# A change to a kernel

A Trainium2 kernel in Tile. Each change is traced through the code before it is run; then its result is given, and at the end why.

## The inputs

From the reference program:

~~~python
D_MODEL = 1024
BATCH = 1
SEQ = 512
DEPTH = 2
GRID_W = 64
PLE_DIM = 256
N_EVEN = (DEPTH + 1) // 2
N_ODD = DEPTH // 2
EPS = 1e-6
RWKV_HEADS = 8
RWKV_HEAD_DIM = 64
RWKV_WIDTH = RWKV_HEADS * RWKV_HEAD_DIM
DECAY_RANK = 64
ICLR_RANK = 64
GATE_RANK = 128
RWKV_SHIFT_COLS = 3 * RWKV_WIDTH + DECAY_RANK + ICLR_RANK
RWKV_COLS = RWKV_SHIFT_COLS + GATE_RANK
RWKV_GN_EPS = 64e-5
HYENA_WIDTH = D_MODEL - RWKV_WIDTH
HYENA_COLS = 3 * HYENA_WIDTH
SHORT_CONV = 3
FILTER_EMB = 17
FILTER_HIDDEN = 64
DECAY_MIN = math.log(1e-2) / 1.5
DECAY_MAX = math.log(1e-2) / 0.3
IN_COLS = RWKV_COLS + HYENA_COLS
NA_HEADS = 16
NA_HEAD_DIM = D_MODEL // NA_HEADS
NA_WIN_ROWS_MAX = 8
NA_WIN_COLS = 16
D_FF = 2816
FFN_CONV = 3
HEAD_DIM = 64
MIX_WIDTH = D_MODEL
N_HEADS_DIL = (MIX_WIDTH // 2) // HEAD_DIM
DIL_CONFIGS = ((128, 1), (512, 4), (2048, 16))
N_HEADS_MLA = (MIX_WIDTH // 2) // HEAD_DIM
MLA_NOPE = HEAD_DIM
MLA_ROPE = HEAD_DIM // 2
MLA_V = HEAD_DIM
Q_LORA = D_MODEL // 4
def setup_inputs(seed=0):
    out = dict(first_inputs(seed))
    for name, value in second_inputs(seed + 1).items():
        if name != "x":
            out[name + "_2"] = value
    return out
def setup_inputs(seed=0):
    import zlib
    import numpy as np
    out = dict(_drawn_inputs(seed))
    spreads = {}
    factors = {'rwkv_w_up': 4.985,
     'rwkv_a0': 4.795,
     'rwkv_k_k': 8.0,
     'rwkv_k_a': 8.0,
     'rwkv_ln_w': 8.0,
     'rwkv_ln_b': 8.0,
     'hy_f_freq': 3.183,
     'na_norm': 8.0,
     'na_q_g': 8.0,
     'na_k_g': 8.0,
     'na_rpb': 6.662,
     'ffn_norm': 3.646,
     'ffn_conv_b': 3.58,
     'ple_norm': 8.0,
     'b_mod_2': 4.707,
     'g_norm_mix_2': 8.0,
     'g_q_dil_2': 8.0,
     'g_k_dil_2': 8.0,
     'g_cq_2': 8.0,
     'w_q_up_2': 3.897,
     'g_ckv_2': 8.0,
     'g_q_nope_2': 23.927,
     'g_q_rope_2': 28.118,
     'g_k_nope_2': 28.326,
     'g_k_rope_2': 26.398,
     'g_norm_mlp_2': 7.566}
    for name, (base, spread) in spreads.items():
        noise = np.random.default_rng([zlib.crc32(name.encode()), seed]).standard_normal(out[name].shape)
        drawn = base * np.exp(spread * noise) if base else spread * noise
        out[name] = jnp.asarray(drawn.astype(out[name].dtype))
    for name, factor in factors.items():
        out[name] = (out[name] * factor).astype(out[name].dtype)
    return out
~~~

## The kernel

This version passes the check below. Parts that the changes do not touch are left out, as marked.

~~~python
import math
from contextlib import ExitStack, contextmanager
import numpy as np
import concourse.bass as bass
import concourse.tile as tile
from concourse import mybir
F32 = mybir.dt.float32
F32R = mybir.dt.float32r
I32 = mybir.dt.int32
AF = mybir.ActivationFunctionType
ALU = mybir.AluOpType
AX = mybir.AxisListType
PSUM = bass.MemoryType.PSUM
P = 128
D = 1024
S = 512
NKD = D // P
DFF = 2816
EPS = 1e-6
# ... lines 20 to 24 left out
        self.cols, self.at = [], {}
# ... lines 26 to 28 left out
        self.at[name] = len(self.cols)
# ... lines 30 to 32 left out
def layout(inp):
# ... lines 34 to 49 left out
    out["na_qk"] = tiles_of(w[:, : 2 * D])
    out["na_v"] = np.ascontiguousarray(
        w[:, 2 * D :].reshape(NKD, P, 2, 512).transpose(2, 0, 1, 3).reshape(16, P, 1, 512)
# ... lines 53 to 55 left out
    vec.add("na_qg", np.tile(a["na_q_g"][0], 2))
    vec.add("na_kg", np.tile(a["na_k_g"][0], 2))
    out["rpb"] = np.ascontiguousarray(np.pad(a["na_rpb"][0].transpose(0, 2, 1), ((0, 0), (8, 8), (0, 0))))
    mask = []
    for c0, k0, n in ((0, 0, 24), (16, 8, 32), (48, 40, 24)):
# ... lines 61 to 63 left out
        mask.append(np.repeat(np.repeat(np.where(ok, 0, -1e30), 8, 0), 8, 1))
# ... lines 65 to 67 left out
    for i in range(2):
# ... lines 69 to 77 left out
        out[f"in_r{i}"] = np.ascontiguousarray(
            np.concatenate([rope, rope[:, sw]], axis=1).reshape(NKD, P, 64).transpose(1, 0, 2)[None]
        )
        out[f"in_v{i}"] = np.ascontiguousarray(w[:, 1024:1536].reshape(NKD, P, 1, 512))
        u = a["w_q_up_2"][i].reshape(256, 8, 96)
        out[f"q_up{i}"] = tiles_of(
# ... lines 84 to 86 left out
        out[f"kn_up{i}"] = tiles_of(np.ascontiguousarray(u[..., :64].reshape(P, 512)))
# ... lines 88 to 96 left out
        vec.add(f"gqr{i}", np.tile(g, 4))
        vec.add(f"gqs{i}", np.tile(g[sw], 4))
# ... lines 99 to 108 left out
    rows = [([2 * j + (p >= 64) for p in range(P)], 64) for j in range(8)]
    rows += [([16] * P, 256), ([17] * P, 128), ([18 if p < 64 else -1 for p in range(P)], 32)]
    rows += [([16 + 4 * j + p // 32 for p in range(P)], 32) for j in range(2)]
    sel = np.zeros((P, len(rows), 32), np.float32)
    cast = np.zeros((64, len(rows), P), np.float32)
    for j, (r, cnt) in enumerate(rows):
# ... lines 115 to 122 left out
    return out, vec.at
def mix_layout(a, out, vec):
# ... lines 125 to 148 left out
    for d, (inc, exc, mid) in enumerate(((i <= j, i < j, i < 32), (i >= j, i > j, i >= 32))):
        for c in (slice(0, 64), slice(64, P)):
# ... lines 151 to 158 left out
    lev.append([m.T for m in lev[0]])
# ... lines 160 to 168 left out
    out["hy_feats"] = np.ascontiguousarray(np.concatenate([t, np.cos(ang64), -np.sin(ang64)], 1).T.astype(f32))
    lo, hi = math.log(1e-2) / 1.5, math.log(1e-2) / 0.3
    deltas = np.abs(np.linspace(lo, hi, 512, dtype=f32))
    decay = np.exp((-t * deltas).astype(np.float64)).astype(f32)
    out["hy_decay"] = np.ascontiguousarray(decay.reshape(4, P, 512).transpose(1, 0, 2))
    n, f = np.arange(S)[:, None], np.arange(S)[None, :]
    th = 2 * math.pi * ((n * f) % (2 * S)) / (2 * S)
    fc, fs = np.cos(th), -np.sin(th)
    fs[:, 0] = (-1.0) ** np.arange(S)
    out["dft_c"], out["dft_s"] = tiles_of(fc.astype(f32)), tiles_of(fs.astype(f32))
# ... lines 179 to 184 stand in the diff
        self.bg = []
        pool = lambda name, **k: ctx.enter_context(tc.tile_pool(name=name, bufs=1, **k))
        self.const = pool("const")
        self.wp = pool("wp")
        self.xp = pool("xp")
        self.dram = pool("dram", space=bass.MemoryType.DRAM)
        nc = self.nc
        self.vecs = self.const.tile([P, ins["vecs"].shape[1]], F32, name="vecs")
# ... lines 193 to 197 left out
        self.weng = nc.gpsimd
# ... lines 199 to 201 left out
    def make_x(self):
        pool = self.ctx.enter_context(self.tc.tile_pool(name="x", bufs=1, side="right"))
        self.x = [pool.tile([P, S], F32, name=f"xr{k}") for k in range(NKD)]
    def load(self):
        self.make_x()
        for k in range(NKD):
            self.nc.scalar.dma_start(self.x[k], self.ins["xT"][:, k])
    def v(self, name, i=0):
        c = self.at[name] + i
        return self.vecs[:, c : c + 1]
# ... lines 212 to 214 left out
    def tmp(self):
        return self.xp.tile([P, S], F32, name="tmp", bufs=3)
    @contextmanager
    def banks(self, **n):
        with self.tc.tile_pool(name="ps", bufs=1, space=PSUM) as self.ps:
            self.nb = n
            yield
    def psum(self, kind="g"):
        return self.ps.tile([P, S], F32, name=f"ps_{kind}", tag=f"ps_{kind}", bufs=self.nb[kind])
    def tick(self, n=1):
        for _ in range(n):
            for g in list(self.bg):
                if next(g, self) is self:
                    self.bg.remove(g)
    def split_weights(self, wd, m, k0, k1):
        nc = self.nc
        n = k1 - k0
        shape = [P, n, wd.shape[3]]
        raw = self.wp.tile(shape, F32, name="raw", tag="raw", bufs=3)
        nc.sync.dma_start(raw, wd[m, :, k0:k1])
        h = self.wp.tile(shape, F32R, name="wh", tag="wh", bufs=self.nw)
        l = self.wp.tile(shape, F32R, name="wl", tag="wl", bufs=self.nw)
        nc.scalar.activation(h, raw, AF.Copy)
        self.weng.tensor_sub(l, raw, h.bitcast(F32))
        return h, l
    def split(self, h, l, src, eng=None):
        nc = self.nc
        nc.scalar.activation(h, src, AF.Copy)
        (eng or nc.vector).tensor_sub(l, src, h.bitcast(F32))
    def mm3(self, out, wh, wl, xh, xl, first, last):
        nc = self.nc
        nc.tensor.matmul(out, wh, xh, start=first, stop=False)
        nc.tensor.matmul(out, wh, xl, start=False, stop=False)
        nc.tensor.matmul(out, wl, xh, start=False, stop=last)
    def gemm(self, wd, ms, xs, evac, k0=0, k1=None, lead=0, tick=1):
        k1 = wd.shape[2] if k1 is None else k1
        ms = list(ms)
        groups = ([ms[:lead]] if lead else []) + [[m] for m in ms[lead:]]
        for g in groups:
            pss = [self.psum() for m in g]
            for c in range(k0, k1, 4):
                n = min(4, k1 - c)
                ws = [self.split_weights(wd, m, c, c + n) for m in g]
                for i in range(n):
                    k = c - k0 + i
                    xh, xl = xs[k]
                    for (h, l), o in zip(ws, pss):
                        self.mm3(o[: wd.shape[3]], h[:, i], l[:, i], xh, xl, k == 0, k == k1 - k0 - 1)
            for m, o in zip(g, pss):
                evac(m, o)
                self.tick(tick)
    def rsqrt(self, out, v, scale, eps, pool, tag, ty=None, op=ALU.add):
        nc = self.nc
        t, y = ty or [pool.tile(list(out.shape), F32, name=f"rs_{c}{tag}", bufs=2) for c in "ty"]
        nc.vector.tensor_scalar(t, v, scale, eps, ALU.mult, op)
        nc.scalar.activation(y, t, AF.Abs_reciprocal_sqrt)
        nc.vector.scalar_tensor_tensor(t, t, -0.5, y, ALU.mult, ALU.mult)
        nc.vector.tensor_mul(t, t, y)
        nc.vector.scalar_tensor_tensor(out, t, 1.5, y, ALU.add, ALU.mult)
# ... lines 274 to 277 left out
    def rms(self, perm=False):
        nc = self.nc
        acc = None
        for k in range(NKD):
            acc = self.add_square(acc, self.xv(k, perm), perm)
        return self.rms_of(acc)
    def add_square(self, acc, x, perm=False):
        nc = self.nc
        sq = self.tmp()
        nc.scalar.activation(self.tv(sq, perm), x, AF.Square)
        if acc is not None:
            nc.gpsimd.tensor_add(sq, sq, acc)
        return sq
    def rms_of(self, acc):
        nc = self.nc
        o = self.psum("a")
# ... lines 294 to 296 left out
        self.rsqrt(rc, o[:, : S // P], 1.0 / D, EPS, self.xp, "n")
        o = self.psum("a")
        for j in range(S // P):
            nc.tensor.matmul(o[:, j * P : (j + 1) * P], rc[:, j : j + 1].to_broadcast([P, P]), self.ident, start=True, stop=True)
        r = self.xp.tile([P, S], F32, name="R", tag="R", bufs=1)
        nc.scalar.activation(r, o, AF.Copy)
        return r, rc
    def scaled_parts(self, g, perm=False):
        nc = self.nc
        return [self.scaled_part(g, k, self.xv(k, perm), perm) for k in range(NKD)]
    def scaled_part(self, g, k, x, perm=False):
# ... lines 308 to 310 left out
        nc.scalar.activation(hv, x, AF.Copy, scale=self.v(g, k))
        nc.vector.scalar_tensor_tensor(lv, x, self.v(g, k), hv.bitcast(F32), ALU.mult, ALU.subtract)
        return h, l
    def ffn(self, i):
# ... lines 315 to 317 left out
        xs = self.scaled_parts(f"ffn_norm{i}")
        R, _ = self.rms()
        with tc.tile_pool(name=f"ffn{i}", bufs=1) as pool:
            def conv(o, m):
                u = pool.tile([P, S], F32, name="u", bufs=3)
                nc.vector.tensor_mul(u, o, R)
# ... lines 324 to 345 left out
    def ple(self, i):
        nc, tc = self.nc, self.tc
        with tc.tile_pool(name=f"ple{i}", bufs=1) as pool:
# ... lines 349 to 353 left out
            xs = self.scaled_parts(f"ple_norm{i}")
            R, _ = self.rms()
# ... lines 356 to 368 left out
    def mod(self):
# ... lines 370 to 376 left out
        self.mpool = self.bgctx.enter_context(self.tc.tile_pool(name="mod", bufs=1))
        self.bg.append(self.mod_steps(act))
        self.edges()
    def mod_steps(self, act):
# ... lines 381 to 383 left out
        def load(n):
            if n < len(steps):
                i, c, k = steps[n]
                ws.append(self.mpool.tile([P, D], F32, name="wmod", tag="wmod", bufs=3))
# ... lines 388 to 415 left out
    def modulated_parts(self, i, c):
        nc = self.nc
        R, _ = self.rms()
        xs = []
# ... lines 420 to 429 left out
    def mlp(self, i):
        nc, tc = self.nc, self.tc
        xs = self.modulated_parts(i, 1)
# ... lines 433 to 449 left out
    def mix(self):
        nc, tc = self.nc, self.tc
        with ExitStack() as ctx:
# ... lines 453 to 460 left out
            xs, acc = [], None
# ... lines 462 to 468 left out
            R, _ = self.rms_of(acc)
            z = {}
            def take(m, o):
                t = zp.tile([P, S + 2], F32, name="z", tag="z", bufs=6)
                nc.gpsimd.memset(t[:, :1], 0.0)
                nc.gpsimd.memset(t[:, S + 1 :], 0.0)
                nc.vector.tensor_mul(t[:, 1 : S + 1], o, R)
                z[m] = t
# ... lines 477 to 490 left out
            rp = ctx.enter_context(tc.tile_pool(name="rwkv", bufs=1, side="right"))
            self.rw_states(rp, c)
            pp = ctx.enter_context(tc.tile_pool(name="rwprep", bufs=1, side="right"))
# ... lines 494 to 505 left out
            fill, prev = filler(), None
            for g in range(8):
# ... lines 508 to 519 left out
                if g == 7:
# ... lines 521 to 523 left out
                    fill = filler2()
# ... lines 525 to 549 left out
    def rw_setup(self, mp):
        nc, ins = self.nc, self.ins
# ... lines 552 to 571 left out
        raw = self.tmp().rearrange("p (a b c) -> p a b c", a=2, b=2)
# ... lines 573 to 606 left out
        gate = [self.xp.tile([P, S], F32R, name="tmp", bufs=3) for i in range(2)]
# ... lines 608 to 613 left out
    def rw_norms(self, mp, c, z):
        nc = self.nc
        ss = self.psum("a")
# ... lines 617 to 621 left out
        c.rs = self.small_rsqrt(ss, mp, "kk", 64.0, 1e-24, ALU.max)
# ... lines 623 to 626 left out
    def rw_prep(self, rp, pp, c, z, p, d):
        nc, ins = self.nc, self.ins
        LOGW = -math.exp(-0.5)
        new = lambda dt=F32: pp.tile([P, S], dt, name="pt", tag="pt", bufs=7)
        raw = pp.tile([P, 2, P], F32, name="upraw", bufs=1)
# ... lines 632 to 643 left out
        sg = new()
        v4 = lambda t: t.rearrange("p (a b) -> p a b", a=4)
        nc.vector.tensor_add(v4(sg), v4(o), w0[:, None, :].to_broadcast([P, 4, P]))
        nc.scalar.activation(sg, sg, AF.Tanh, scale=0.5)
# ... lines 648 to 660 left out
        last, first = (63, 0) if d == 0 else (0, 63)
# ... lines 662 to 665 left out
        nxt, cur = (slice(1, 8), slice(0, 7)) if d == 0 else (slice(0, 7), slice(1, 8))
# ... lines 667 to 677 left out
        nc.scalar.activation(k, a, AF.Identity, scale=c.ka[:, 1, p : p + 1], bias=c.ka[:, 0, p : p + 1])
# ... lines 679 to 710 left out
    def rw_invert(self, rp, c, d, g):
        nc = self.nc
        KR, BK, v = g["KR"], g["BK"], g["v"]
        new = lambda n, b: rp.tile([P, 4, 2, 64], F32, name=n, bufs=b)
# ... lines 715 to 809 left out
    def rw_chain(self, rp, c, g):
# ... lines 811 to 815 left out
        order = range(8) if d == 0 else range(7, -1, -1)
# ... lines 817 to 857 left out
    def rw_out(self, c, p, g, out=None):
# ... lines 859 to 863 left out
        sq, t, gate = self.tmp(), self.tmp(), self.tmp()
# ... lines 865 to 867 left out
        nc.tensor.matmul(o, c.blocks, sq, start=True, stop=True)
# ... lines 869 to 879 left out
    def hy_filter(self, pool):
        nc, ins = self.nc, self.ins
# ... lines 882 to 901 left out
        raw = pool.tile([P, 2], F32, name="altraw")
# ... lines 903 to 905 left out
        for j in range(4):
# ... lines 907 to 909 left out
            for d in range(2):
# ... lines 911 to 914 left out
                sq = pool.tile([P, S], F32, name="sq", bufs=4)
# ... lines 916 to 933 left out
        self.rsqrt(self.hy_n, o[:, :4], 1.0, EPS, pool, "h")
        self.spec = self.dram.tile([2, 4, P, S], F32, name="spec")
        ny = self.psum("c")
# ... lines 937 to 939 left out
        yield
        def store(part, m, o):
            t = pool.tile([P, S], F32, name="pm", bufs=3)
            nc.scalar.activation(t, o, AF.Copy)
            if part == 1 and m == 0:
                nc.scalar.activation(t[:1], ny[:1], AF.Copy)
            nc.gpsimd.dma_start(self.spec[part, m], t)
        for part, wd, parts in ((0, ins["dft_c"], plus), (1, ins["dft_s"], minus)):
            for m in range(4):
                self.gemm(wd, [m], parts, lambda m, o: store(part, m, o), tick=0)
                yield
    def hy_conv(self, pool, xs, R):
        nc = self.nc
        c = {}
        def evac(m, o):
            u = self.tmp()
            nc.vector.tensor_mul(u, o, R)
            part, i = divmod(m, 4)
# ... lines 958 to 964 left out
        for m in range(4):
            for p in (1, 2, 0):
                self.gemm(self.ins["hy_in"], [m + 4 * p], xs, evac)
                yield
    def conv3(self, c, u, w, b, m):
        nc = self.nc
        nc.scalar.activation(c, u, AF.Identity, scale=self.v(f"{w}w1", m), bias=self.v(b, m))
        nc.vector.scalar_tensor_tensor(c[:, 1:], u[:, : S - 1], self.v(f"{w}w0", m), c[:, 1:], ALU.mult, ALU.add)
        nc.vector.scalar_tensor_tensor(c[:, : S - 1], u[:, 1:], self.v(f"{w}w2", m), c[:, : S - 1], ALU.mult, ALU.add)
    def hy_long(self, pool, pp):
# ... lines 975 to 978 left out
        for c in range(4):
            s = t2()
            nc.gpsimd.dma_start(s, self.spill[c])
            o = self.psum()
            for j in range(4):
                nc.tensor.transpose(o[:, j * P : (j + 1) * P], s[:, j * P : (j + 1) * P], self.ident)
            for j in range(4):
                t = slice(c * P, (c + 1) * P)
                self.split(st[j][0][:, t], st[j][1][:, t], o[:, j * P : (j + 1) * P])
        yield
        spec = [self.pair(k) for k in range(NKD)]
        held = {}
        def product(m, i, o):
            t = t2()
            nc.scalar.activation(t, o, AF.Copy)
# ... lines 994 to 997 left out
            kr, ki = self.tmp(), self.tmp()
# ... lines 999 to 1011 left out
            for k, t in ((m, re), (4 + m, a)):
                self.split(*spec[k], t)
        for m in range(4):
            self.gemm(self.ins["dft_c"], [m], st, lambda _, o: product(m, 0, o))
            self.gemm(self.ins["dft_s"], [m], st, lambda _, o: product(m, 1, o))
            yield
        yt = [pt().bitcast(F32) for j in range(4)]
        for m in range(4):
            self.gemm(self.ins["idft"], [m], spec, lambda m, o: nc.scalar.activation(yt[m], o, AF.Copy))
            yield
        outs = []
        for c in range(4):
# ... lines 1024 to 1026 left out
            o = self.psum()
# ... lines 1028 to 1033 left out
            self.split(h, l, s)
            outs.append((h, l))
            if "yb" in self.dbg:
                nc.sync.dma_start(self.dbg["yb"][:, c], s)
        yield outs
    def edges(self):
# ... lines 1040 to 1043 left out
        self.bg.append(self.edge_steps(self.mpool))
    def edge_steps(self, pool):
# ... lines 1046 to 1048 left out
        yield
        for h0 in range(0, 16, 4):
            mst = pool.tile([P, 4, 256], F32, name="mst")
            for i in range(16):
# ... lines 1053 to 1056 left out
                if i % 4 == 3:
                    yield
            nc.scalar.activation(mst, mst, AF.Copy, scale=8.0)
            for h in range(4):
                b = pool.tile([P, 640], F32, name="nb", tag="nb", bufs=2)
# ... lines 1062 to 1064 left out
                yield
    def na(self):
        nc, tc = self.nc, self.tc
        with ExitStack() as ctx:
            pool = ctx.enter_context(tc.tile_pool(name="na", bufs=1))
            raw, rs, sums = {}, {}, {}
            new = lambda: pool.tile([P, S], F32, name="raw", tag="raw", bufs=18)
            vh = [pool.tile([P, D], F32R, name=f"vh{j}") for j in range(4)]
            vl = [pool.tile([P, D], F32R, name=f"vl{j}") for j in range(4)]
            def value(j, o, c):
# ... lines 1075 to 1115 stand in the diff
                nc.vector.tensor_add(x, x, self.tv(o, True))
            es = [[pool.tile([P, P * len(t[4])], F32, name=f"e{b}{j}") for j, t in enumerate(self.TQ)] for b in range(2)]
# ... lines 1118 to 1143 stand in the diff
        nc = self.nc
        bias = pool.tile([P, 640], F32, name="bias", bufs=2)
        nc.sync.dma_start(bias, self.nbias[h])
        qs, kh, kl = self.stacked(q, k, h, pool)
        pth = pool.tile([P, 10, P], F32R, name="pth", bufs=2)
        ptl = pool.tile([P, 10, P], F32R, name="ptl", bufs=2)
        for j, (k0, n, o0, b0, kts) in enumerate(self.TQ):
            o = self.psum("s")
            q = qs[:, j * P : (j + 1) * P]
            nc.tensor.matmul(o[:, :n], q, kh[:, k0 : k0 + n], start=True, stop=False)
# ... lines 1154 to 1160 stand in the diff
            nk = len(kts)
            for t in range(nk):
                nc.tensor.transpose(o[:, t * P : (t + 1) * P], e[:, t * P : (t + 1) * P], self.ident)
            o = o[:, : nk * P].rearrange("p (t c) -> p t c", c=P)
            b = (0, 1, 4, 7)[j]
            b = slice(b, b + 2 * nk - 1, 2)
            nc.scalar.activation(pth[:, b], o, AF.Copy)
            nc.vector.tensor_sub(ptl[:, b], o, pth[:, b].bitcast(F32))
        o = self.psum("o")[:64]
        c = slice(64 * h, 64 * h + 64)
        parts = ((1, 0, 3, 2), (2, 3, 4, 7), (2, 1, 3, 5), (0, 0, 2, 0), (3, 2, 4, 8))
        for i, (k, j0, j1, b) in enumerate(parts):
# ... lines 1173 to 1184 stand in the diff
        nc.sync.dma_start(kh[r2].bitcast(F32), kh[r].bitcast(F32))
        nc.gpsimd.tensor_sub(kl[r], k, kh[r].bitcast(F32))
        nc.sync.dma_start(kl[r2].bitcast(F32), kl[r].bitcast(F32))
# ... lines 1188 to 1200 stand in the diff
        nc = self.nc
        c = self.const
        self.sel = c.tile(list(self.ins["sel"].shape), F32, name="sel")
        nc.sync.dma_start(self.sel, self.ins["sel"])
        self.cast = c.tile(list(self.ins["cast"].shape), F32R, name="cast")
        n = self.cast.shape[1]
        with self.tc.tile_pool(name="setup1", bufs=1) as pool:
            raw = pool.tile([64, n, P], F32, name="castraw")
            nc.sync.dma_start(raw, self.ins["cast"])
            nc.scalar.activation(self.cast, raw, AF.Copy)
    def setup2(self):
        nc = self.nc
        c = self.const2 = self.ctx.enter_context(self.tc.tile_pool(name="const2", bufs=1))
        self.cos = c.tile([P, S], F32, name="cos")
        self.sin = c.tile([P, S], F32, name="sin")
# ... lines 1216 to 1221 left out
        self.bg.append(self.bias_steps(bp, dist, ln))
    def bias_steps(self, pool, dist, ln):
        nc = self.nc
        pi = pool.tile([P, S], I32, name="pi")
        nc.sync.dma_start(pi, self.ins["pos"].to_broadcast([P, S]))
# ... lines 1227 to 1229 left out
        for n, src in (("k", pi), ("q", qi)):
            hi, lo = [pool.tile(list(src.shape), F32, name=f"{n}{i}") for i in range(2)]
            t = pool.tile(list(src.shape), I32, name="ti", bufs=2)
            nc.vector.tensor_scalar(t, src, 12, None, ALU.arith_shift_right)
            nc.vector.tensor_copy(hi, t)
            nc.vector.tensor_scalar(hi, hi, 4096.0, None, ALU.mult)
            t = pool.tile(list(src.shape), I32, name="ti", bufs=2)
            nc.vector.tensor_scalar(t, src, 4095, None, ALU.bitwise_and)
            nc.vector.tensor_copy(lo, t)
            parts += [hi, lo]
            yield
        khi, klo, qhi, qlo = parts
        for j in range(4):
            t = self.tmp()
# ... lines 1244 to 1246 left out
            yield
# ... lines 1248 to 1251 left out
        yield
        nc.scalar.activation(self.sin, ang, AF.Sin, scale=self.v("rope_sign"))
# ... lines 1254 to 1257 left out
        nc.scalar.activation(self.cos, ang, AF.Sin)
        yield
        for h in range(8):
            for j in range(4):
                b = pool.tile([P, S], F32, name="b", tag="b", bufs=2)
                nc.scalar.activation(b, dist[:, j], AF.Copy, scale=-8.0 * 2.0 ** -(h + 1))
                nc.gpsimd.tensor_add(b, b, ln[:, 384 - P * j :][:, :S])
                nc.sync.dma_start(self.dbias[h, j], b)
                yield
    def reduce_turns(self, ang, pool, shape):
        nc = self.nc
        n = pool.tile(shape, F32, name="turns", bufs=2)
        big = 12582912.0
        nc.vector.tensor_scalar(n, ang, 1 / (2 * math.pi), big, ALU.mult, ALU.add)
        nc.vector.tensor_scalar(n, n, -big, None, ALU.add)
        rest = 2 * math.pi
        for bits in (5, 13, 21, None):
            part = rest if bits is None else math.floor(rest * 2.0**bits) / 2.0**bits
            rest -= part
            nc.vector.scalar_tensor_tensor(ang, n, -part, ang, ALU.mult, ALU.add)
        nc.vector.tensor_scalar(ang, ang, 3.1415925, -3.1415925, ALU.min, ALU.max)
# ... lines 1279 to 1288 stand in the diff
        return rs
    def cast_rows(self, rs, j, kind="a"):
        o = self.psum(kind)
        self.nc.tensor.matmul(o, self.cast[:, j], rs, start=True, stop=True)
        return o
    def by_token(self, wd, xs, put):
        nk = len(xs)
        for js in ([[j] for j in range(4)] if nk == 1 else [range(4)]):
            pss = [self.psum() for _ in js]
            for k in range(nk):
                if k or not js[0]:
                    wh, wl = self.split_weights(wd, k, 0, 1)
                xh, xl = xs[k]
                for j, o in zip(js, pss):
                    t = slice(j * P, (j + 1) * P)
                    self.mm3(o, xh[:, t], xl[:, t], wh[:, 0], wl[:, 0], k == 0, k == nk - 1)
            for j, o in zip(js, pss):
                put(j, o)
                self.tick()
    def values(self, wd, xs, pool):
        vs = []
        def put(j, o):
            h = pool.tile([P, S], F32R, name="vh", tag="vh", bufs=8)
            l = pool.tile([P, S], F32R, name="vl", tag="vl", bufs=8)
            self.split(h, l, o)
            vs.append((h, l))
        self.by_token(wd, xs, put)
        return vs
    def head(self, scores, scale, vs, col, pool, put):
        nc = self.nc
        out = self.psum("o")[:64]
        for half in range(2):
            pth = pool.tile([P, 2, 4, P], F32R, name="pth", bufs=2)
            ptl = pool.tile([P, 2, 4, P], F32R, name="ptl", bufs=2)
            for jj in range(2):
                s, mx = scores(2 * half + jj)
                e = pool.tile([P, S], F32, name="e", bufs=3)
                self.probabilities(e, s, mx, scale, pool, nc.scalar if jj else nc.vector)
                o = self.psum("t")
                for k in range(4):
                    nc.tensor.transpose(o[:, k * P : (k + 1) * P], e[:, k * P : (k + 1) * P], self.ident)
                nc.scalar.activation(pth[:, jj], o, AF.Copy)
                nc.vector.tensor_sub(ptl[:, jj], o, pth[:, jj].bitcast(F32))
            w = slice(half * 256, half * 256 + 256)
            for k, (vh, vl) in enumerate(vs):
                v = slice(col, col + 64)
                self.mm3(out[:, w], vh[:, v], vl[:, v], pth[:, :, k], ptl[:, :, k], k == 0, k == 3)
        put(out)
    def attn(self, i):
        nc, tc = self.nc, self.tc
        with ExitStack() as ctx:
            pool = ctx.enter_context(tc.tile_pool(name=f"attn{i}", bufs=1))
# ... lines 1341 to 1353 stand in the diff
                ss = self.psum("a")
                self.gemm(self.ins[f"in_f{i}"], range(3), xs, lambda m, o: take(m, o, pat[m], ss, m == 0), lead=3)
                self.gemm(self.ins[f"in_r{i}"], [0], xs, lambda m, o: take("r", o, 10, ss, rows=64))
                self.gemm(self.ins[f"in_f{i}"], range(3, 11), xs, lambda m, o: take(m, o, pat[m], ss, False, m == 10))
                rs = self.small_rsqrt(ss, pool, "A")
                vs = self.values(self.ins[f"in_v{i}"], xs, pool)
                def normed(name, j, g, k):
                    h, l = self.pair(k)
                    o = self.cast_rows(rs, j)
                    t = raw.pop(name)
                    nc.vector.scalar_tensor_tensor(t, t, g, o, ALU.mult, ALU.mult)
                    self.split(h, l, t, nc.gpsimd)
                    return h, l
                cq = [normed(m, 8, self.v(f"gcq{i}", m), 5 + m) for m in range(2)]
                ckv = [normed(2, 9, self.v(f"gckv{i}"), 7)]
            ctx.enter_context(self.banks(g=2, a=1, s=2, t=2, o=1))
            outs = {k: self.pair(k) for k in range(4)}
            def put(h, o):
                oh, ol = outs[h // 2]
                r = slice(64 * (h % 2), 64 * (h % 2) + 64)
                nc.scalar.activation(oh[r], o, AF.Copy)
                nc.vector.tensor_sub(ol[r], o, oh[r].bitcast(F32))
            mla = {}
            def prepare():
                ss = self.psum("a")
# ... lines 1379 to 1409 stand in the diff
                for _ in range(2):
                    next(fill, None)
            for _ in fill:
                pass
# ... lines 1414 to 1431 stand in the diff
            g = self.v(f"gkr{i}")
            nc.vector.scalar_tensor_tensor(t[:32], kr[:32], g[:32], self.cos[:32], ALU.mult, ALU.mult)
            nc.vector.scalar_tensor_tensor(t[32:64], kr[32:64], g[32:64], self.sin[32:64], ALU.mult, ALU.mult)
            krot = self.tmp()[:32]
            nc.vector.tensor_add(krot, t[:32], t[32:64])
# ... lines 1437 to 1476 stand in the diff
                self.gemm(self.ins[f"out2{i}"], [h], first, add, 0, 4)
            self.gemm(self.ins[f"out2{i}"], range(NKD), [outs[k] for k in range(4, NKD)], add, 4, NKD)
    def store(self):
        for k in range(NKD):
            self.nc.sync.dma_start(self.out[:, k], self.x[k])
STAGES = "mix mod ffn.0 ple.0 drain na setup2 ffn.1 drain ple.1 attn.0 mlp.0 attn.1 mlp.1".split()
def body(ctx, tc, ins, at, out, stages=None, dbg=None):
    net = Net(ctx, tc, ins, at, out)
    net.dbg = dbg or {}
    for s in stages or STAGES:
        name, *args = s.split(".")
# ... lines 1488 to 1490 left out
def kernel(**inputs):
    import concourse.bacc as bacc
    from concourse.bass_utils import run_bass_kernel_spmd
    arrays, at = layout(inputs)
    nc = bacc.Bacc("TRN2", target_bir_lowering=False, num_devices=1)
    ins = {
        n: nc.dram_tensor(f"in_{n}", v.shape, mybir.dt.from_np(v.dtype), kind="ExternalInput").ap()
        for n, v in arrays.items()
    }
    out = nc.dram_tensor("out_xT", (P, NKD, S), F32, kind="ExternalOutput").ap()
    with tile.TileContext(nc, schedule_with_timeline_sim=True) as tc, ExitStack() as ctx:
        body(ctx, tc, ins, at, out)
# ... lines 1503 to 1505 left out
~~~

## The check

Each version is built for the chip and then run in the instruction-level simulator with its race detector on. The run must end, and the outputs must be finite and agree with the reference within bounds. A version can fail by a data race, a semaphore race, a deadlock, NaN or inf, wrong values, a read of memory that it has not written, or a refusal by the build. The simulator fills memory that was never written with NaN and refuses most reads of bytes that still belong to an earlier tile. Tile gives a tile its slot at its first write; tiles of one tag take their slots in the order in which the code first writes them, while other ready work may be reordered; a deadlock over slots is found when the kernel is built.

## Change 1, to the kernel above

~~~diff
--- before.py
+++ after.py
@@ -179,6 +179,7 @@
     wt = np.where(np.arange(S) == 0, 1.0, 2.0)[:, None] / (2 * S)
     out["idft"] = tiles_of(np.concatenate([wt * fc.T, wt * fs.T], 0).astype(f32))
     out["alt"] = np.tile(((-1.0) ** np.arange(P)).astype(f32)[:, None], (1, 2))
+HD = 10
 class Net:
     def __init__(self, ctx, tc, ins, at, out):
         self.tc, self.nc, self.ins, self.at, self.out = tc, tc.nc, ins, at, out
@@ -1075,41 +1076,50 @@
                 h, l = vh[j][:, c], vl[j][:, c]
                 nc.scalar.activation(h, o, AF.Copy, scale=rc[:, j : j + 1])
                 nc.vector.scalar_tensor_tensor(l, o, rc[:, j : j + 1], h.bitcast(F32), ALU.mult, ALU.subtract)
+            order = lambda b: [m + w for m in range(4 * b, 4 * b + 4) for w in (0, 8)]
+            def take(m, o):
+                w, p = divmod(m, 8)
+                b, j = p // 4, 4 * w + p % 4
+                if j == 0:
+                    sums[b] = self.psum("a")
+                t = new()
+                nc.vector.tensor_mul(t, o, R)
+                raw[m] = t
+                sq = self.tmp()
+                nc.scalar.activation(sq, t, AF.Square)
+                self.head_sums(sums[b], j, sq, j == 0, j == 7)
+                if j == 7:
+                    rs[b] = self.small_rsqrt(sums[b], pool, f"{b}")
             with self.banks(g=5, a=3):
                 xs = self.scaled_parts("na_norm", True)
                 R, rc = self.rms(True)
-                def take(m, o):
-                    w, h = divmod(m, 8)
-                    if h == 0:
-                        sums[w] = self.psum("a")
-                    t = new()
-                    nc.vector.tensor_mul(t, o, R)
-                    raw[m] = t
-                    sq = self.tmp()
-                    nc.scalar.activation(sq, t, AF.Square)
-                    self.head_sums(sums[w], h, sq, h == 0, h == 7)
-                    if h == 7:
-                        rs[w] = self.small_rsqrt(sums[w], pool, f"{w}")
-                self.gemm(self.ins["na_qk"], [m + w for m in range(8) for w in (0, 8)], xs, take, lead=4)
-                self.by_token(self.ins["na_v"][:8], xs, lambda j, o: value(j, o, slice(0, 512)))
+                self.gemm(self.ins["na_qk"], order(0), xs, take, lead=4)
             ctx.enter_context(self.banks(g=2, a=1, s=2, t=2, o=1))
+            def values(q):
+                pss = [self.psum() for _ in range(2)]
+                at = [o[:, c : c + 256] for o in pss for c in (0, 256)]
+                wd = self.ins["na_v"][8 * (q // 2) : 8 * (q // 2) + 8, :, :, 256 * (q % 2) : 256 * (q % 2) + 256]
+                for k in range(NKD):
+                    wh, wl = self.split_weights(wd, k, 0, 1)
+                    xh, xl = xs[k]
+                    for j, o in enumerate(at):
+                        t = slice(j * P, (j + 1) * P)
+                        for i, (a, b) in enumerate(((xh, wh), (xl, wh), (xh, wl))):
+                            nc.tensor.matmul(
+                                o, a[:, t], b[:, 0], start=k + i + j % 2 == 0,
+                                stop=k == NKD - 1 and i == 2 and j % 2 == 1,
+                            )
+                    if k % 2:
+                        yield
+                for j, o in enumerate(at):
+                    value(j, o, slice(256 * q, 256 * q + 256))
             def rest():
-                for q in (2, 3):
-                    pss = [self.psum() for _ in range(2)]
-                    at = [o[:, c : c + 256] for o in pss for c in (0, 256)]
-                    for k in range(NKD):
-                        wh, wl = self.split_weights(self.ins["na_v"][8 * (q // 2) + k :, :, :, 256 * (q % 2) :][:, :, :, :256], 0, 0, 1)
-                        for j, o in enumerate(at):
-                            t = slice(j * P, (j + 1) * P)
-                            xh, xl = xs[k]
-                            for i, (a, b) in enumerate(((xh, wh), (xl, wh), (xh, wl))):
-                                nc.tensor.matmul(
-                                    o, a[:, t], b[:, 0], start=k + i + j % 2 == 0, stop=k == NKD - 1 and i == 2 and j % 2 == 1
-                                )
-                        if k % 2:
-                            yield
-                    for j, o in enumerate(at):
-                        value(j, o, slice(256 * q, 256 * q + 256))
+                yield from values(1)
+                for m in order(1):
+                    self.gemm(self.ins["na_qk"], [m], xs, take)
+                    yield
+                yield from values(2)
+                yield from values(3)
             outs = []
             def add(m, o):
                 x = self.xv(m, True)
@@ -1118,26 +1128,28 @@
             for e2 in es:
                 for e in e2:
                     nc.gpsimd.memset(e, 0.0)
+            for _ in values(0):
+                pass
             fill = rest()
-            self.weng = nc.vector
             for h in range(16):
-                m, r = h // 2, slice(64 * (h % 2), 64 * (h % 2) + 64)
-                if h % 2 == 0:
-                    outs.append([new().bitcast(F32R) for _ in range(2)])
-                    for name, w, g in ((m, 0, "na_qg"), (8 + m, 1, "na_kg")):
-                        o = self.cast_rows(rs[w], m)
-                        nc.vector.scalar_tensor_tensor(raw[name], raw[name], self.v(g), o, ALU.mult, ALU.mult)
-                o = self.na_head(h, raw[m], raw[8 + m], vh, vl, es[h % 2], pool)
-                oh, ol = outs[m]
-                nc.scalar.activation(oh[r], o, AF.Copy)
-                nc.vector.tensor_sub(ol[r], o, oh[r].bitcast(F32))
+                with tc.high_priority(offset=2000):
+                    m, r = h // 2, slice(64 * (h % 2), 64 * (h % 2) + 64)
+                    if h % 2 == 0:
+                        outs.append([new().bitcast(F32R) for _ in range(2)])
+                        for name, j, g in ((m, m % 4, "na_qg"), (8 + m, 4 + m % 4, "na_kg")):
+                            o = self.cast_rows(rs[m // 4], j, "s")
+                            nc.vector.scalar_tensor_tensor(raw[name], raw[name], self.v(g), o, ALU.mult, ALU.mult)
+                    o = self.na_head(h, raw[m], raw[8 + m], vh, vl, es[h % 2], pool)
+                    oh, ol = outs[m]
+                    nc.scalar.activation(oh[r], o, AF.Copy)
+                    nc.vector.tensor_sub(ol[r], o, oh[r].bitcast(F32))
                 if h < 8:
-                    next(fill, None)
+                    for _ in range(2):
+                        next(fill)
                 else:
                     for _ in fill:
                         pass
                     self.gemm(self.ins["na_out"], [h - 8], outs[:4], add, 0, 4)
-            self.weng = nc.gpsimd
             self.gemm(self.ins["na_out"], range(NKD), outs[4:], add, 4, NKD)
     TQ = [(0, 192, 0, 64, (0, 1)), (64, 256, 192, 0, (0, 1, 2)), (192, 256, 192, 0, (1, 2, 3)), (320, 192, 448, 0, (2, 3))]
     def na_head(self, h, q, k, vh, vl, es, pool):
@@ -1154,7 +1166,7 @@
             nc.tensor.matmul(o[:, :n], q, kl[:, k0 : k0 + n], start=False, stop=True)
             e = es[j]
             ev = e[:, k0 - P * kts[0] :][:, :n]
-            mx = pool.tile([P, 1], F32, name="mx", bufs=6)
+            mx = pool.tile([P, 1], F32, name="mx", bufs=8)
             nc.vector.tensor_tensor_reduce(ev, o[:, :n], bias[:, o0 : o0 + n], 1.0, -3e38, ALU.add, ALU.max, mx)
             self.probabilities(ev, ev, mx, 0.125, pool, nc.scalar if j % 2 else nc.vector)
             o = self.psum("t")
@@ -1173,12 +1185,12 @@
             b = slice(b, b + j1 - j0)
             self.mm3(o[:, j0 * P : j1 * P], vh[k][:, c], vl[k][:, c], pth[:, b], ptl[:, b], i == 0, i == 4)
         return o
-    def stacked(self, q, k, h, pool):
+    def stacked(self, q, k, h, pool, bufs=6):
         nc = self.nc
         r = slice(64 * (h % 2), 64 * (h % 2) + 64)
         r2 = slice(64, P) if h % 2 == 0 else slice(0, 64)
         q, k = q[r], k[r]
-        qs, kh, kl = [pool.tile([P, S], F32R, name="hd", tag="hd", bufs=6) for _ in range(3)]
+        qs, kh, kl = [pool.tile([P, S], F32R, name="hd", tag="hd", bufs=bufs) for _ in range(3)]
         nc.scalar.activation(qs[r], q, AF.Copy)
         nc.gpsimd.tensor_sub(qs[r2], q, qs[r].bitcast(F32))
         nc.scalar.activation(kh[r], k, AF.Copy)
@@ -1188,13 +1200,15 @@
         return qs, kh, kl
     def probabilities(self, e, s, mx, scale, pool, eng):
         nc = self.nc
-        nb = pool.tile([P, 1], F32, name="nb", bufs=6)
+        nb = pool.tile([P, 1], F32, name="nb", bufs=8)
         nc.vector.tensor_scalar(nb, mx, -scale, None, ALU.mult)
-        sm = pool.tile([P, 1], F32, name="sm", bufs=6)
+        sm = pool.tile([P, 1], F32, name="sm", bufs=8)
         nc.scalar.activation(e, s, AF.Exp, scale=scale, bias=nb, accum_out=sm)
         nc.vector.reciprocal(sm, sm)
         if eng is nc.scalar:
             nc.scalar.activation(e, e, AF.Copy, scale=sm)
+        elif eng is nc.gpsimd:
+            eng.tensor_mul(e, e, sm.to_broadcast(list(e.shape)))
         else:
             eng.tensor_scalar(e, e, sm, None, ALU.mult)
     def setup1(self):
@@ -1279,10 +1293,19 @@
     def head_sums(self, o, j, sq, first, last):
         k = sq.shape[0]
         self.nc.tensor.matmul(o[:32], self.sel[:k, j], sq, start=first, stop=last)
-    def small_rsqrt(self, o, pool, tag, scale=1.0, eps=EPS, op=ALU.add):
+    def small_rsqrt(self, o, pool, tag, scale=1.0, eps=EPS, op=ALU.add, eng=None):
         nc = self.nc
         t, y = self.tmp()[:32], self.tmp()[:32]
-        self.rsqrt(y, o[:32], scale, eps, pool, "s", (t, y), op)
+        if eng is None:
+            self.rsqrt(y, o[:32], scale, eps, pool, "s", (t, y), op)
+        else:
+            n = self.tmp()[:32]
+            nc.vector.tensor_scalar(t, o[:32], scale, eps, ALU.mult, op)
+            nc.scalar.activation(y, t, AF.Abs_reciprocal_sqrt)
+            eng.tensor_mul(t, t, y)
+            eng.tensor_mul(n, t, y)
+            eng.tensor_scalar(n, n, -0.5, 1.5, ALU.mult, ALU.add)
+            eng.tensor_mul(y, y, n)
         rs = pool.tile([64, S], F32R, name=f"rs{tag}")
         nc.scalar.activation(rs[:32], y, AF.Copy)
         nc.vector.tensor_sub(rs[32:], y, rs[:32].bitcast(F32))
@@ -1341,13 +1364,16 @@
             raw = {}
             new = lambda: pool.tile([P, S], F32, name="raw", tag="raw", bufs=16)
             pat = {0: 8, 1: 8, 2: 9} | {3 + m: m for m in range(8)}
-            def take(name, o, j=None, sums=None, first=False, last=False, rows=P):
+            def take(name, o, j=None, sums=None, first=False, last=False, rows=P, late=False):
                 t = new()
                 nc.scalar.activation(t[:rows], o[:rows], AF.Copy)
                 raw[name] = t
                 if j is not None:
                     sq = self.tmp()
-                    nc.scalar.activation(sq[:rows], o[:rows], AF.Square)
+                    if late:
+                        nc.gpsimd.tensor_mul(sq, t, t)
+                    else:
+                        nc.scalar.activation(sq[:rows], o[:rows], AF.Square)
                     self.head_sums(sums, j, sq[:rows], first, last)
             with self.banks(g=6, a=2):
                 xs = self.modulated_parts(i, 0)
@@ -1379,31 +1405,36 @@
                 pat = {m: m for m in range(4)} | {4: 11, 5: 12}
                 for m in range(8):
                     self.gemm(
-                        self.ins[f"q_up{i}"], [m], cq, lambda m, o: take(f"q{m}", o, pat.get(m), ss, m == 0)
+                        self.ins[f"q_up{i}"], [m], cq, lambda m, o: take(f"q{m}", o, pat.get(m), ss, m == 0, late=True)
                     )
                     yield
                 for m in range(4):
                     self.gemm(
-                        self.ins[f"kn_up{i}"], [m], ckv, lambda m, o: take(f"k{m}", o, 4 + m, ss, False, m == 3)
+                        self.ins[f"kn_up{i}"], [m], ckv, lambda m, o: take(f"k{m}", o, 4 + m, ss, False, m == 3, late=True)
                     )
                     yield
-                mla["rs"] = self.small_rsqrt(ss, pool, "B")
+                mla["rs"] = self.small_rsqrt(ss, pool, "B", eng=nc.gpsimd)
                 mla["vs"] = self.values(self.ins[f"v_up{i}"], ckv, pool)
-            fill = prepare()
-            for h in range(8):
-                m, r = h // 2, slice(64 * (h % 2), 64 * (h % 2) + 64)
+            def ready(h):
+                m = h // 2
                 if h % 2 == 0:
                     for name, j, g in ((3 + m, m, "gq"), (7 + m, 4 + m, "gk")):
-                        o = self.cast_rows(rs, j, "s")
+                        o = self.cast_rows(rs, j, "g")
                         nc.vector.scalar_tensor_tensor(raw[name], raw[name], self.v(f"{g}{i}"), o, ALU.mult, ALU.mult)
-                qs, kh, kl = self.stacked(raw[3 + m], raw[7 + m], h, pool)
+                return self.stacked(raw[3 + m], raw[7 + m], h, pool, HD)
+            fill = prepare()
+            nxt = ready(0)
+            for h in range(8):
+                qs, kh, kl = nxt
+                if h < 7:
+                    nxt = ready(h + 1)
                 def scores(j):
                     b = pool.tile([P, S], F32, name="b", bufs=3)
                     nc.sync.dma_start(b, self.dbias[h, j])
                     o = self.psum("s")
                     nc.tensor.matmul(o, qs[:, j * P : (j + 1) * P], kh, start=True, stop=False)
                     nc.tensor.matmul(o, qs[:, j * P : (j + 1) * P], kl, start=False, stop=True)
-                    mx = pool.tile([P, 1], F32, name="mx", bufs=6)
+                    mx = pool.tile([P, 1], F32, name="mx", bufs=8)
                     nc.vector.tensor_tensor_reduce(b, o, b, 1.0, -3e38, ALU.add, ALU.max, mx)
                     return b, mx
                 self.head(scores, 0.125, vs, 64 * h, pool, lambda o: put(h, o))
@@ -1414,18 +1445,18 @@
             rsb, vs = mla["rs"], mla["vs"]
             outs.update({k: self.pair(k) for k in range(4, NKD)})
             cg, sg = new(), new()
-            nc.vector.tensor_scalar(cg, self.cos, self.v(f"gqr{i}"), None, ALU.mult)
-            nc.vector.tensor_scalar(sg, self.sin, self.v(f"gqs{i}"), None, ALU.mult)
+            nc.scalar.activation(cg, self.cos, AF.Copy, scale=self.v(f"gqr{i}"))
+            nc.scalar.activation(sg, self.sin, AF.Copy, scale=self.v(f"gqs{i}"))
             rot = []
             for j in range(2):
                 x1, x2 = raw.pop(f"q{4 + j}"), raw.pop(f"q{6 + j}")
-                nc.vector.tensor_mul(x1, x1, cg)
+                nc.gpsimd.tensor_mul(x1, x1, cg)
                 nc.gpsimd.tensor_mul(x2, x2, sg)
                 nc.gpsimd.tensor_add(x1, x1, x2)
                 o = self.cast_rows(rsb, 11 + j)
                 nc.vector.tensor_mul(x1, x1, o)
                 xh, xl = x2.bitcast(F32R), new().bitcast(F32R)
-                self.split(xh, xl, x1)
+                self.split(xh, xl, x1, nc.gpsimd)
                 rot.append((xh, xl))
             kr = raw.pop("r")
             t = self.tmp()
@@ -1437,40 +1468,46 @@
             o = self.cast_rows(rs, 10)
             nc.vector.tensor_mul(krot, krot, o[:32])
             own, shared, rows = (slice(0, 64), slice(64, P)), (slice(64, 96), slice(0, 32)), (slice(0, 96), slice(0, P))
-            keys = [[pool.tile([P, S], F32R, name=f"key{b}{j}") for j in range(2)] for b in range(2)]
+            keys = [[pool.tile([P, S], F32R, name="hd", tag="hd", bufs=HD) for j in range(2)] for b in range(2)]
             for b in range(2):
                 nc.scalar.activation(keys[b][0][shared[b]], krot, AF.Copy)
                 nc.vector.tensor_sub(keys[b][1][shared[b]], krot, keys[b][0][shared[b]].bitcast(F32))
                 if b:
                     for t in keys[b]:
-                        nc.vector.memset(t[32:64].bitcast(F32), 0.0)
+                        nc.gpsimd.memset(t[32:64].bitcast(F32), 0.0)
             def add(m, o):
                 nc.vector.scalar_tensor_tensor(
                     self.x[m], o, self.mods[i][:, 2, m : m + 1], self.x[m], ALU.mult, ALU.add
                 )
-            first = [outs[k] for k in range(4)]
-            for h in range(8):
+            def prepared(h):
                 m, b = h // 2, h % 2
                 r, r2 = own[b], shared[b]
                 if b == 0:
                     for name, g, j in ((f"q{m}", "gqn", m), (f"k{m}", "gkn", 4 + m)):
-                        o = self.cast_rows(rsb, j)
+                        o = self.cast_rows(rsb, j, "a")
                         nc.vector.scalar_tensor_tensor(raw[name], raw[name], self.v(f"{g}{i}"), o, ALU.mult, ALU.mult)
-                query = [pool.tile([P, S], F32R, name="hd", tag="hd", bufs=6) for _ in range(2)]
+                query = [pool.tile([P, S], F32R, name="hd", tag="hd", bufs=HD) for _ in range(2)]
                 key = keys[b]
                 for t, name in ((query, f"q{m}"), (key, f"k{m}")):
                     nc.scalar.activation(t[0][r], raw[name][r], AF.Copy)
                     nc.gpsimd.tensor_sub(t[1][r], raw[name][r], t[0][r].bitcast(F32))
                 for t, src in zip(query, rot[h // 4]):
-                    nc.sync.dma_start(t[r2].bitcast(F32), src[32 * (h % 4) : 32 * (h % 4) + 32].bitcast(F32))
+                    src = src[32 * (h % 4) : 32 * (h % 4) + 32]
+                    nc.sync.dma_start(t[r2].bitcast(F32), src.bitcast(F32))
                     if b:
                         nc.gpsimd.memset(t[32:64].bitcast(F32), 0.0)
-                qh, ql, kh, kl = [t[rows[b]] for t in query + key]
+                return [t[rows[b]] for t in query + key]
+            first = [outs[k] for k in range(4)]
+            nxt = prepared(0)
+            for h in range(8):
+                qh, ql, kh, kl = nxt
+                if h < 7:
+                    nxt = prepared(h + 1)
                 def scores(j):
                     o = self.psum("s")
                     t = slice(j * P, (j + 1) * P)
                     self.mm3(o, qh[:, t], ql[:, t], kh, kl, True, True)
-                    mx = pool.tile([P, 1], F32, name="mx", bufs=6)
+                    mx = pool.tile([P, 1], F32, name="mx", bufs=8)
                     nc.vector.tensor_reduce(mx, o, AX.X, ALU.max)
                     return o, mx
                 self.head(scores, 96.0**-0.5, vs, 64 * h, pool, lambda o: put(8 + h, o))
~~~

### Trace

1. Hunks in order.
- `HD = 10`.
- `na`: `take` regrouped by block b; first `banks` runs only `order(0)`; new generator `values(q)`; `rest` = values(1), `order(1)` gemms, values(2), values(3). Touches ps_a, ps_g, tags raw (18), tmp (3), `rs`, vh/vl.
- Head loop: `values(0)` up front, `weng` stays gpsimd, `tc.high_priority`, `cast_rows(rs[m // 4], j, "s")`, two `next(fill)` per head.
- mx, nb, sm bufs 6 to 8; `stacked` takes `bufs`; an unused gpsimd branch in `probabilities`.
- `small_rsqrt`: `eng` branch, third tmp tile.
- attn `take`: `late` squares on GpSimd.
- `prepare`/`ready`: lookahead by one head, cast bank "g", hd bufs 10.
- cg/sg on ScalarE, x1 multiply and split on GpSimd.
- keys move into tag hd; `prepared(h)` lookahead writes `keys[b]`.

2. `take` indices. order(0) = 0,8,1,9,2,10,3,11 gives j = 0,4,1,5,2,6,3,7: start first, stop last. order(1) = 4,12,...,7,15 gives the same j with b=1. `sel` row j puts the two halves at rows 2j, 2j+1, count 64, and the reader uses j = m%4 for q and 4+m%4 for k from `rs[m // 4]`. Writer and reader agree: m=5 is p=5, b=1, j=1; m=13 is j=5.

3. Yield count. values yields at k=1,3,5,7: 4 each; total 4+8+4+4 = 20. Heads 0 to 7 call `next(fill)` 16 times, so no StopIteration.
- After h=0,1: the four yields of values(1); its evacuation has not been traced.
- After h=2: call 5 traces `value` for columns 256:512, then gemm m=4. Head 4 is the first reader of column 256 (`64 * h`). In time.
- Calls 5 to 12 (h=2 to 5): order(1); `rs[1]` is set in call 12. First use at h=8.
- Calls 13 to 16: values(2) matmuls. Evacuation of columns 512:768 is traced in `for _ in fill` after head 8.
Does head 8 read `vh[k][:, 512:576]` before it is written? Yes by this count: h=7 takes the `h < 8` branch with calls 15 and 16 (k=5, k=7 yields), then the body for h=8 runs `na_head(8)` with `c = slice(512, 576)` before the `else` branch.

4. Testing step 3 against the old code. There `rest` had q=2,3 with 8 calls: calls 1 to 4 q=2 matmuls, call 5 evacuates q=2, calls 5 to 8 q=3 matmuls, q=3 evacuated after head 8, first needed at head 12. So the old order wrote columns 512:768 after head 4. In the new code the count again: call 1 k=1, 2 k=3, 3 k=5, 4 k=7 (q=1); 5 m=4, 6 m=12, 7 m=5, 8 m=13, 9 m=6, 10 m=14, 11 m=7, 12 m=15; 13 k=1, 14 k=3, 15 k=5, 16 k=7 (q=2). The generator is suspended at `yield` inside the k loop at k=7; `for j, o in enumerate(at): value(...)` follows the loop. `tick` inside `gemm` advances `self.bg` only, and `fill` is not appended there. Hunk boundaries leave no omitted lines between the head body and `next(fill)`.

5. What head 8 meets. `mm3(o[...], vh[k][:, c], vl[k][:, c], ...)` reads columns 512:576 of all four vh/vl tiles. Writers traced before it: values(0) columns 0:256, values(1) columns 256:512. The old `by_token` also stopped at 512. Dependencies follow trace order, so the later `value` write of 512:768 is no producer for this read; where tracked it is ordered after the read. The tiles have held their slots since values(0), but these 256 bytes per partition are unwritten by them. The pool `na` opens after `mix`, `mod`, `ffn.0`, `ple.0`, whose pools (`ffn0`, `ple0`, the mod pool) took and released SBUF, so the bytes most likely belong to an earlier tile and the read is refused. If that range were virgin, the read would be of memory that was never written. Either way the run fails at head 8.

6. Earlier failure at build: raw slots in `na`, 18. order(0) takes 8, outs[0] 2 (10), outs[1] at h=2 (12). raw[0], raw[8] free after head 1's `stacked` (10). After h=2: +2 (12); after h=3 +2 (14), raw[1], raw[9] free (12); outs[2] (14); +2 (16); after h=5 +2 with raw[2], raw[10] free (16); outs[3] first written at the end of head 6 (18). Head 7 frees raw[3], raw[11]; outs[4] takes them; each later pair frees two before the next outs. Peak 18, every release traced earlier than the waiting write.

7. PSUM in `na`: 2+1+2+2+1 = 8 banks. values holds both g slots until its evacuation; heads use s, t, o only, and the next g user is always traced after the evacuation. `sums[1]` holds the single a slot, and `cast_rows` has moved to "s", which avoids that slot. Flags in values: `start` only at k=0, i=0, j even, the first write to each bank; j odd overwrites cleared columns 256:512. This is the idiom that the Trainium skill, PSUM — Partial Sum Buffer, allows for disjoint columns. `xs` and `R` come from pools outside `banks`.

8. hd slots in attn, 10. `ready` keeps two heads live: 6. Then 4 keys plus 2 queries for each of two heads: 8. Space: keys were 4 separate 2 KiB tiles plus 6 hd; now 10 hd, 20 KiB both ways. `ready` on bank g: `prepare` gemms complete within each call, so no slot is held across a yield.

9. `prepared(h+1)` writes `keys[(h+1) % 2]` while head h reads `keys[h % 2]`; the last reader of the written pair, head h-1, is traced earlier. `raw[f"k{m}"]` is scaled at even h only, for its own m. The views stay valid.

10. New operands. `nc.gpsimd.tensor_mul(sq, t, t)` reads SBUF with 128 rows. The `eng` branch reads PSUM only on VectorE; n = t·y², y·(1.5 − 0.5n) matches the Newton step; three tmp tiles fit bufs=3. GpSimd `split` reads x1 in SBUF. `nc.gpsimd.memset(t[32:64])` has the form of the query memset on the same engine. The Trainium skill does not say anything on `tc.high_priority`; it is left out of the verdict.

11. Weighing. Slots, banks and operands close. The one fault is in `na`: sixteen `next(fill)` calls stop one short of the evacuation of values(2), so `na_head(8)` reads `vh`/`vl` columns 512:576 before any write, on every schedule. The forecast is a refused read of stale bytes.

Verdict before the run: it reads memory that it has not written, or goes out of bounds (chance of passing: 4 in 100).

### Result

The version read memory that it had not written, or went out of bounds.

~~~text
RuntimeError: Attempt to read data for sbuf tensor vh1_10407 (id: 1737) accessed memory that's potentially conflicting with
  - wmod_9968 (line 388, 
~~~

## Trying a fix

Steps 3 to 5 found it. vh1_10407 is `vh[1]`, whose columns 512:576 head 8 reads; wmod_9968, created at line 388, is the earlier tile; the message is cut there. A seventeenth `next(fill)` must precede head 8; a third step at every head would exhaust the twenty yields.

~~~diff
--- before.py
+++ after.py
@@ -1145,5 +1145,5 @@
                     nc.vector.tensor_sub(ol[r], o, oh[r].bitcast(F32))
                 if h < 8:
-                    for _ in range(2):
+                    for _ in range(2 + (h == 7)):
                         next(fill)
                 else:
~~~

Call 17 traces all four `value` writes of columns 512:768 before head 8 and stops at the k=1 yield of values(3). Seventeen calls stay below twenty yields. values(3) takes both g banks after their evacuation and ends before the first `na_out` gemm, ahead of head 12. No tile is added. The remaining risk lies in the attention stages, which the stopped run had not reached, though their slots and banks count out. Chance of passing: 85 in 100.

The patched version passed the check.

The run confirms that write order was the fault and that the attention hunks pass together with it, though no hunk was tested alone; the patched version was not run on a chip. The patch cures: call 17 traces the missing writes before head 8. It moves the k = 0 and k = 1 matmuls of `values(3)` from after head 8 to before it. Moving the k = 7 `yield` to after the `value` loop should mend it as well: the count stays at twenty yields, and call 16 then traces the writes of columns 512:768. A `yield` added there with the k = 7 one kept would not, because the writes would come still later, in call 18.

## Why change 1 failed

The deciding rule comes from the check: most reads of bytes that still belong to an earlier tile are refused. Tile orders a read behind the writes traced before it, and a write traced later cannot supply it. The passing kernel was protected because the fifth `next(fill, None)`, after head 4, evacuated q = 2. A chip would be harmed too (not run): no write precedes the read, so head 8 multiplies stale bytes.

The trace in hindsight. Steps 3 to 5 decided it and hold. The result settles the doubt of step 5: the bytes belonged to an earlier tile of the mod pool, so the read was refused. Step 5 guessed at SBUF addresses and at the release of the mod pool, whose lines are left out; step 7 rested on left-out lines of `scaled_part` for the pool of `xs`. Step 10 left `tc.high_priority` open; the patched version keeps it, as it keeps the slot counts of steps 6 and 8, and passes.

To carry over. When work is moved into a generator that a loop advances a fixed number of times, count the `next` calls against the yields and check whether every write that a reader needs stands before the yield at which the last call ahead of that reader stops.
